# A change to a kernel

A Trainium2 kernel in raw Bass. Each change is traced through the code before it is run; then its result is given, and at the end why.

## The inputs

From the reference program:

~~~python
D_MODEL = 1024
BATCH = 1
SEQ = 256
DEPTH = 2
CTX_LEN = 256
GRID_W = 64
HEAD_DIM = 64
BRANCH_WIDTH = 512
N_BRANCH = 3
CONV_WIDTH = BRANCH_WIDTH
CONV_K = 3
NA_HEADS = BRANCH_WIDTH // HEAD_DIM
NA_WIDTH = NA_HEADS * HEAD_DIM
NA_ROWS_MAX = 8
NA_COLS = 16
NA_QCOL_BLOCK = 16
NA_KCOL_BLOCK = 32
SW_Q_HEADS = BRANCH_WIDTH // HEAD_DIM
SW_KV_HEADS = 2
SW_Q_WIDTH = SW_Q_HEADS * HEAD_DIM
SW_KV_WIDTH = SW_KV_HEADS * HEAD_DIM
SW_WINDOW = 128
SW_BLOCK = 128
ROPE_BASE = 10000.0
ROPE_AXIS_FREQS = HEAD_DIM // 4
N_EXPERTS = 16
EXPERT_FF = 1024
CAPACITY_FACTOR = 2
RMS_EPS = 1e-6
NEG = -1e30
IN_SPLITS = [CONV_WIDTH] * 3 + [NA_WIDTH] * 3 + [SW_Q_WIDTH, SW_KV_WIDTH, SW_KV_WIDTH] + [D_MODEL] * N_BRANCH
IN_WIDTH = 3 * CONV_WIDTH + 3 * NA_WIDTH + SW_Q_WIDTH + 2 * SW_KV_WIDTH + N_BRANCH * D_MODEL
kernel_name = 'hybrid_dit_conv_natten_swa_ec_moe'
_drawn_inputs = setup_inputs
def setup_inputs(seed: int = 0) -> dict:
    key = jax.random.key(seed)
    ks = jax.random.split(key, 19)
    D = D_MODEL
    def nrm(k, shape, scale):
        return jax.random.normal(k, shape, jnp.float32) * scale
    return {
        'x': nrm(ks[0], (BATCH, SEQ, D), 1.0),
        'c': nrm(ks[1], (BATCH, D), 1.0),
        'ctx': nrm(ks[2], (BATCH, CTX_LEN, D), 1.0),
        'c_ctx': nrm(ks[3], (D,), 1.0),
        'w_ada': nrm(ks[4], (DEPTH, D, 6 * D), 0.5 * D ** -0.5),
        'b_ada': nrm(ks[5], (DEPTH, 6 * D), 0.02),
        'g_mix': 1.0 + nrm(ks[6], (DEPTH, D), 0.02),
        'w_in': nrm(ks[7], (DEPTH, D, IN_WIDTH), D ** -0.5),
        'conv_w': nrm(ks[8], (DEPTH, CONV_K, CONV_WIDTH), CONV_K ** -0.5),
        'na_rpb': nrm(ks[9], (DEPTH, NA_HEADS, 2 * NA_ROWS_MAX - 1, 2 * NA_COLS - 1), 0.1),
        'sw_sink': nrm(ks[10], (DEPTH, SW_Q_HEADS), 0.5),
        'w_branch': nrm(ks[11], (DEPTH, N_BRANCH, BRANCH_WIDTH, D), BRANCH_WIDTH ** -0.5),
        'w_out': nrm(ks[12], (DEPTH, D, D), D ** -0.5),
        'g_ffn': 1.0 + nrm(ks[13], (DEPTH, D), 0.02),
        'w_router': nrm(ks[14], (DEPTH, D, N_EXPERTS), D ** -0.5),
        'w_exp_gate': nrm(ks[15], (DEPTH, N_EXPERTS, D, EXPERT_FF), D ** -0.5),
        'w_exp_up': nrm(ks[16], (DEPTH, N_EXPERTS, D, EXPERT_FF), D ** -0.5),
        'w_exp_down': nrm(ks[17], (DEPTH, N_EXPERTS, EXPERT_FF, D), EXPERT_FF ** -0.5),
        'g_final': 1.0 + nrm(ks[18], (D,), 0.02),
    }
def setup_inputs(seed=0):
    import zlib
    import numpy as np
    out = dict(_drawn_inputs(seed))
    spreads = {}
    factors = {'g_mix': 4.159, 'na_rpb': 45.019, 'sw_sink': 8.0, 'g_ffn': 5.275, 'g_final': 8.302}
    for name, (base, spread) in spreads.items():
        noise = np.random.default_rng([zlib.crc32(name.encode()), seed]).standard_normal(out[name].shape)
        drawn = base * np.exp(spread * noise) if base else spread * noise
        out[name] = __import__('jax').numpy.asarray(drawn.astype(out[name].dtype))
    for name, factor in factors.items():
        out[name] = (out[name] * factor).astype(out[name].dtype)
    return out
~~~

## The kernel

This version passes the check below. Parts that the changes do not touch are left out, as marked.

~~~python
from contextlib import ExitStack
import numpy as np
import concourse.bass as bass
from concourse import mybir
D = 1024
SEQ = 256
CTX = 256
TOK = SEQ + CTX
DEPTH = 2
GRID_W = 64
HD = 64
BW = 512
NE = 16
# ... lines 14 to 17 left out
NTT = TOK // 128
# ... lines 19 to 22 left out
SLOT = 4096
# ... lines 24 to 34 left out
NBLK = 3
# ... lines 36 to 83 left out
        self.bank = bank
        self.before = before
# ... lines 86 to 102 left out
        self.half = half
# ... lines 104 to 121 left out
        self.ns = ns
# ... lines 123 to 158 left out
class Plan:
# ... lines 160 to 174 left out
        self.sums = 0
# ... lines 176 to 185 left out
    def tile(self, act=False, dve=False, bank=None, counted=True):
# ... lines 187 to 189 left out
        if own:
            bank = self.turn % NBLK
# ... lines 192 to 213 left out
        before = [free] if free else [c for a, b, c in self.occupants if a < hi and lo < b]
# ... lines 215 to 235 left out
def make_plan():
# ... lines 237 to 292 left out
    def ada(l, c, loaded=None, buffer=0):
        def go():
            halves = loaded or [P.load([(0, (4, 512), ("w_ada", l, 512 * c, 512, 4 * r, 4))]) for r in range(2)]
            v, half = c // 2, c % 2
            mm = P.tile(dve=True)
# ... lines 298 to 309 left out
    def window_ada(l, c, pieces):
        mm = P.tile(act=True)
# ... lines 312 to 318 left out
    for l in range(DEPTH):
        P.layer = l
        last = l == DEPTH - 1
# ... lines 322 to 532 left out
        for p in range(KB):
# ... lines 534 to 537 left out
            sums = dpair(0, p)
# ... lines 539 to 541 left out
        for p in range(KB):
            nxt, atoms = qk("sw", p + 1) if p + 1 < KB else (None, [])
            sums = dpair(1, p)
            if last:
                mid = len(sums) // 2
                now = ((4,), (5, 6), (7,), (8,))[p]
                sums = sums[:mid] + [("call", ada(l, now[0]))] + sums[mid:] + [("call", ada(l, c)) for c in now[1:]]
# ... lines 549 to 604 left out
        ns = 1 if last else 2
# ... lines 606 to 720 left out
def hybrid_dit_kernel(nc, A, out):
# ... lines 722 to 728 left out
    with ctx:
# ... lines 730 to 740 left out
        R_X = region(16384)
        R_RING = region(NRING * 16384)
        R_HT = R_RING + 6 * 16384
        R_WS = region(8192 * NWS)
        R_MRG = region(16384)
        R_PT = region(12288)
        R_P = region(4096)
        R_BIAS = region(2048)
        R_GT = region(2048)
        R_QT = region(2048)
        R_VSW = region(2048)
        X = sb("X", [128, NTT, D], R_X)
# ... lines 753 to 780 left out
        FT = [sb(f"FT{i}", [128, TOK], R_P + 2048 * i) for i in range(2)]
# ... lines 782 to 788 left out
        XN = sb("XN", [128, NTT, D], R_MRG)
# ... lines 790 to 792 left out
        SQA = sb("SQA", [128, 512], R_BIAS)
# ... lines 794 to 811 left out
        STB = [sb(f"STB{i}", [128, SEQ], R_GT + 1024 * i) for i in range(2)]
        YE = sb("YE", [128, 512], R_WS + 18432)
        GF = sb("GF", [128, D], R_RING + 4 * SLOT)
        CONST = sb("CONST", [128, sum(CONST_W)], region(4 * sum(CONST_W)))
        at = [sum(CONST_W[:i]) for i in range(len(CONST_W) + 1)]
        IDENT = CONST[:, at[0]:at[1]]
# ... lines 818 to 835 left out
        SM = sb("SM", [128, 176], region(704))
        SS, VV, SD, RS, NW = (SM[:, 4 * i:4 * i + 4] for i in range(5))
# ... lines 838 to 848 left out
        SSP = SM[:, 112:128].rearrange("p (t i) -> p t i", i=4)
# ... lines 850 to 854 left out
        BANK = [ctx.enter_context(nc.psum_tensor(f"bank{i}", [128, 512], f32)) for i in range(8)]
        BLK, SB_, TB, PVB = BANK, BANK[3:5], BANK[5:7], BANK[7]
        GAB, UAB, XGB, HTB, YAB, SCB = BANK[0], BANK[1], BANK[2:4], BANK[4], BANK[5], BANK[6:8]
        LGB, LATE = BANK[7], BANK[4:7]
        def sem(name):
            return ctx.enter_context(nc.semaphore(name))
# ... lines 861 to 928 left out
        sc_ready = sem("sc_ready")
        x_added = sem("x_added")
        gf_in = sem("gf_in")
        gained = sem("gained")
        out_scaled = [sem(f"out_scaled{t}") for t in range(2)]
        dve_chain = sem("dve_chain")
        act_chain = sem("act_chain")
        zeroed = sem("zeroed")
        sem_named = {"dve_evicted": dve_evicted, "qk_ready": qk_ready, "mrg_ready": mrg_ready, "ht_ready": ht_ready, "pv_ready": pv_ready}
        w_in = [sem(f"w_in{j}") for j in range(NWIN)]
        expert_in = [sem(f"expert_in{j}") for j in range(max(NSL))]
# ... lines 940 to 945 stand in the diff
        def slot_pieces(l, i):
            j = ORDER[l][i]
            if j < NRING:
                return [ring[:, SLOT * j:SLOT * j + SLOT].rearrange("p (k n) -> p k n", k=4)]
            if j == NRING + 2:
                return [turned_rows[:], CONST[:, at[1]:at[1] + D].rearrange("p (k n) -> p k n", k=1)]
# ... lines 952 to 956 left out
            return ORDER[l][c % NSL[l]] == NRING + 1 and c + NSL[l] < NCH - 2
        def expert_row(l, c, k):
            pieces = slot_pieces(l, c % NSL[l])
            piece, r = [(piece, r) for piece in pieces for r in range(piece.shape[1])][k]
            return piece[:, r, :]
# ... lines 962 to 967 stand in the diff
        def released(t):
            return (dve_evicted, t.dve) if t.dve else (act_evicted, t.act)
        def source(ref):
            name, i, c0, n = ref[:4]
            a = A[name]
            if name == "w_branch":
                a = a.rearrange("l b k n -> (l b) k n")
            rows = slice(128 * ref[4], 128 * (ref[4] + ref[5])) if len(ref) > 4 else slice(None)
# ... lines 976 to 990 left out
        def x_tile(d, ntt):
            return X[:, 0:ntt, 128 * d:128 * d + 128]
        def bcast_rows(row):
            return bass.AP(tensor=row.tensor, offset=row.offset, ap=[[0, 128]] + list(row.ap))
        NCONST, NLATE = 10, DEPTH + 2
        block = ctx.enter_context(nc.Block())
        @block.sync
        def _(sp):
            sp.dma_start(IDENT, A["consts"][:, 0:128]).then_inc(const_in, 16)
            def load_expert(l, c, halves=None):
# ... lines 1001 to 1008 left out
                for i, to in enumerate(pieces):
# ... lines 1010 to 1013 left out
            for l in range(DEPTH + 1):
                for s in P.steps[l]:
                    if s.kind == "load":
# ... lines 1017 to 1020 left out
                        if s.chunk is P.chunks[1]:
                            sp.dma_start(X[:, 0:2, :], A["x"].rearrange("o (t p) d -> p (o t) d", p=128)).then_inc(x_in, 16)
                            sp.dma_start(X[:, 2:4, :], A["ctx"].rearrange("o (t p) d -> p (o t) d", p=128)).then_inc(ctx_in, 16)
                        if s.chunk is P.chunks[9]:
                            sp.dma_start(CONST[:, 128:], A["consts"][:, 128:]).then_inc(late_const_in, 16)
                            for l_ in range(DEPTH):
# ... lines 1027 to 1029 left out
                    elif s.kind == "gt2_bias":
                        sp.wait_ge(pv_ready, s.sets)
                        G = 2 * (s.l + 1)
                        rows, cols = 128 // G, D // G
# ... lines 1034 to 1051 left out
                    elif s.kind == "final":
                        sp.wait_ge(chunk_used, last_in_slot(DEPTH - 1, ORDER[DEPTH - 1].index(1)))
                        sp.dma_start(GF[:], bcast_rows(A["g_final"])).then_inc(gf_in, 16)
                        sp.wait_ge(out_scaled[0], 1)
                        sp.dma_start(out[0, 0:128, :], XN[:, 0, :]).then_inc(out_written, 16)
                        sp.wait_ge(out_written, 32)
        @block.gpsimd
        def _(pool):
# ... lines 1060 to 1068 left out
            pool.wait_ge(rpb_in, 16 * DEPTH)
# ... lines 1070 to 1075 left out
            pool.wait_ge(rpb_saved, 16 * DEPTH)
            for l in range(DEPTH):
                for s in P.steps[l]:
                    if s.kind == "bias":
# ... lines 1080 to 1082 left out
                        if l > waited_layer:
                            waited_layer = l
                            pool.wait_ge(x_added, ADD0[l])
# ... lines 1086 to 1126 left out
        def _(act):
            chain = [0]
            norms = [0]
            def link(ins):
                chain[0] += 1
                ins.then_inc(act_chain, 1)
                act.wait_ge(act_chain, chain[0])
            def norm(s):
                nc.scalar.activation(PRIME[:, 15 + norms[0]:16 + norms[0]], IDENT[:, 0:1], ACT.Sqrt)
                for i in range(s.ntt):
                    tt = i
                    if s.layer == DEPTH:
                        act.wait_ge(x_added, ADD0[DEPTH])
                    elif s.layer > 0:
                        tt = 2 * (i % 2) + i // 2
                        act.wait_ge(x_added, ADD0[s.layer] - ADDS[s.layer - 1] + 2 * (i + 1))
# ... lines 1143 to 1166 left out
            for l in range(DEPTH + 1):
                for s in P.steps[l]:
# ... lines 1169 to 1173 left out
                    elif kind == "split":
# ... lines 1175 to 1178 left out
                        elif s.layer and b.buffer == NWS - 1 and b.out == "ac" and b.i == NWS - 1:
                            act.wait_ge(x_added, ADD0[s.layer])
# ... lines 1181 to 1186 left out
                    elif kind == "presquare":
# ... lines 1188 to 1190 left out
                        for tt in range(s.ntt):
                            if s.d == 0:
                                part, junk = X[:, tt, 0:512], SQA[:]
                            else:
                                part, junk = X[:, tt, 512:768], SQA[:, 0:256]
# ... lines 1196 to 1200 left out
                    elif kind == "xt":
                        act.wait_ge(blk_ready, s.tile.ready)
                        nc.scalar.copy(XT[l][:, s.d, 0:SEQ * s.ns], BLK[s.tile.bank][:, 0:SEQ * s.ns]).then_inc(act_evicted, 1)
# ... lines 1204 to 1213 left out
                    elif kind == "done":
# ... lines 1215 to 1220 left out
                        elif b.out == "v":
                            if l == 0 and b.i == 1:
                                act.wait_ge(rpb_tiled, DEPTH)
# ... lines 1224 to 1280 left out
                    elif kind == "route":
# ... lines 1282 to 1286 left out
                        nc.scalar.activation(PRIME[:, 10 + l:11 + l], IDENT[:, 0:1], ACT.Exp)
                        act.wait_ge(dve_evicted, s.lt.dve)
                        nc.scalar.activation(AFF[:, :, 0:s.ns, :], AFF[:, :, 0:s.ns, :], ACT.Exp).then_inc(aff_exp, 1)
                        def late_bank(i):
                            a = s.early[i]
                            act.wait_ge(blk_ready, a.tile.ready)
                            nc.scalar.copy(MBW[l][i % 2][:], BLK[a.tile.bank][:]).then_inc(act_evicted, 1)
                        late_bank(0)
                        act.wait_ge(rs_ready, norms[0])
                        for tt in range(s.ns, s.ntt):
                            last = nc.scalar.activation(XN[:, tt, :], X[:, tt, :], ACT.Copy, scale=RS[:, tt:tt + 1])
# ... lines 1298 to 1302 left out
                    elif kind == "moe":
                        G = 2 if s.ns == 2 else 4
                        tw, nw = 128 // G, D // G
                        def keep(n):
                            for b in range(s.ns):
                                act.wait_ge(gathered, XG0[l] + s.ns * n + b + 1)
                                nc.scalar.copy(XG[b][:], XGB[b][:]).then_inc(xg_ready, 1)
                        keep(0)
                        for e in range(NE):
# ... lines 1312 to 1319 left out
                            hidt = HIDT[l][e % 2][:, :, 0:tw].rearrange("p (h c) t -> p c h t" if G == 2 else "p (c h) t -> p c h t", h=G)
                            nc.scalar.activation(hidt, HTB[:, 0:8 * tw].rearrange("p (c h t) -> p c h t", h=G, t=tw), ACT.Copy,
                                                 scale=0.5).then_inc(hidt_ready, 1)
                            act.wait_ge(gates_turned, e0 + 1)
                            nc.scalar.copy(STB[e % 2][:], HTB[:, 0:SEQ]).then_inc(stb_ready, 1)
# ... lines 1325 to 1339 stand in the diff
                        act.dma_start(out[0, 128:256, :], XN[:, 1, :]).then_inc(out_written, 16)
        @block.vector
        def _(dve):
            chain = [0]
            counts = dict(norm=0, route=0)
            def link(ins):
                chain[0] += 1
                ins.then_inc(dve_chain, 1)
                dve.wait_ge(dve_chain, chain[0])
# ... lines 1349 to 1352 left out
            def root(ntt):
                n = counts["norm"]
                nc.vector.tensor_scalar(VV[:, 0:ntt], SS[:, 0:ntt], 1.0 / D, EPS, ALU.mult, ALU.add).then_inc(var_ready, 1)
                dve.wait_ge(var_ready, n)
                dve.wait_ge(std_ready, n)
                link(nc.vector.reciprocal(RS[:, 0:ntt], SD[:, 0:ntt]))
                link(nc.vector.tensor_tensor(NW[:, 0:ntt], RS[:, 0:ntt], RS[:, 0:ntt], ALU.mult))
                link(nc.vector.tensor_tensor(NW[:, 0:ntt], NW[:, 0:ntt], VV[:, 0:ntt], ALU.mult))
                link(nc.vector.tensor_scalar(NW[:, 0:ntt], NW[:, 0:ntt], -0.5, 1.5, ALU.mult, ALU.add))
                nc.vector.tensor_tensor(RS[:, 0:ntt], RS[:, 0:ntt], NW[:, 0:ntt], ALU.mult).then_inc(rs_ready, 1)
                dve.wait_ge(rs_ready, n)
            def finish_modulation(s, turned, sums, reduced, natural=False):
                reduced(nc.vector.tensor_reduce(sums, turned, AX.X, ALU.add))
                m = MOD[:, s.l, s.v, 4 * s.half:4 * s.half + 4, :]
                c0, g0 = 48 * s.l + 8 * s.v + 4 * s.half, 96 + 8 * s.l + 4 * s.half
                bias, gain = COLS[:, c0:c0 + 4], COLS[:, g0:g0 + 4]
                ffn = COLS[:, C_FFN:NCOLS].rearrange("p (k r) -> p r k", r=NROW3)
                if natural:
                    m, gain = SCN[:, 4 * s.half:4 * s.half + 4, :], COLS[:, g0 + 16:g0 + 20]
                elif s.v in (SH2, SC2):
                    bias, gain = ffn[:, 4 * s.l + 2 * (s.v - SH2) + s.half, :], ffn[:, 8 + 2 * s.l + s.half, :]
                bias, gain = (v.unsqueeze(2).broadcast_to((128, 4, 2)) for v in (bias, gain))
                add = nc.vector.tensor_tensor(m, sums, bias, ALU.add)
                if s.v in (SH1, SH2):
                    add.then_inc(mod_ready, 1)
                elif s.v == GT1:
                    link(add)
                    nc.vector.tensor_scalar(m, m, 0.5, None, ALU.mult).then_inc(mod_ready, 1)
                else:
                    link(add)
                    link(nc.vector.tensor_scalar(m, m, 1.0, None, ALU.add))
                    nc.vector.tensor_tensor(m, m, gain, ALU.mult).then_inc(mod_ready, 1)
            def by_column(bank):
                return bank[:].rearrange("p (k j c) -> p k c j", k=4, j=4)[:, :, 0:2, :]
            for l in range(DEPTH + 1):
                for s in P.steps[l]:
                    kind = s.kind
                    if kind == "pre":
                        link(nc.vector.memset(CS[:], 0.0))
                        dve.wait_ge(act_evicted, s.tile.act)
                        link(nc.vector.scalar_tensor_tensor(T2, TC, 1.0, COLS[:, C_COND:C_CONV], ALU.add, ALU.mult))
                        nc.vector.tensor_scalar(CS[:, :, 0:2].rearrange("p k s -> p s k"), T2.rearrange("p (s k) -> p s k", s=2),
                                                0.5, None, ALU.mult).then_inc(cs_ready, 1)
# ... lines 1396 to 1401 left out
                    elif kind == "ada":
                        dve.wait_ge(blk_ready, s.tile.ready)
                        nc.vector.tensor_copy(MB[s.buffer][:], BLK[s.tile.bank][:]).then_inc(dve_evicted, 1)
                    elif kind == "ada2":
                        if s.v == GT2V:
# ... lines 1407 to 1409 left out
                            nc.vector.tensor_tensor(g2, BLK[s.out[0].bank][64 * s.half:64 * s.half + 64, :], g2, ALU.add).then_inc(dve_evicted, 1)
# ... lines 1411 to 1423 left out
                    elif kind == "trmod":
                        dve.wait_ge(act_evicted, s.tile.act)
                        link(nc.vector.tensor_copy(HH[:, s.k, :], FT[s.k % 2][:]))
                        nc.vector.tensor_tensor(HL[:, s.k, :], FT[s.k % 2][:], HH[:, s.k, :].bitcast(f32), ALU.subtract).then_inc(ht_ready, 1)
                    elif kind == "done":
# ... lines 1429 to 1433 left out
                        if b.out == "ax":
# ... lines 1435 to 1438 left out
                            nc.vector.tensor_tensor(U[:, b.i, 0:ns, 1:SEQ + 1], t[:, 0:b.n].rearrange("p (s t) -> p s t", s=ns),
                                                    AC[:, b.i, 0:b.n].rearrange("p (s t) -> p s t", s=ns), ALU.mult).then_inc(dve_evicted, 1)
                        elif b.out == "ab":
# ... lines 1442 to 1450 left out
                            nc.vector.tensor_tensor(ct, ct, t[:, 0:b.n].rearrange("p (s t) -> p s t", s=ns), ALU.mult).then_inc(dve_evicted, 1)
# ... lines 1452 to 1456 left out
                        elif b.out == "nq":
                            dve.wait_ge(act_evicted, b.tile.act)
                            nc.vector.scalar_tensor_tensor(QS[b.p % 2][:, 1, 0:b.n], t[:, 0:b.n], HD ** -0.5,
                                                           QS[b.p % 2][:, 0, 0:b.n].bitcast(f32), ALU.mult, ALU.subtract).then_inc(dve_evicted, 1)
# ... lines 1461 to 1463 left out
                        elif b.out == "br":
                            dve.wait_ge(act_evicted, b.gate.tile.act)
                            g, m = GT[:, 0:b.n], MRG[l][:, b.d, 0:b.n]
                            if b.i == 0:
                                nc.vector.scalar_tensor_tensor(m, g, 1.0, t[:, 0:b.n], ALU.add, ALU.mult).then_inc(dve_evicted, 1)
                            else:
                                nc.vector.scalar_tensor_tensor(g, g, 1.0, t[:, 0:b.n], ALU.add, ALU.mult).then_inc(dve_evicted, 1)
# ... lines 1471 to 1476 left out
                    elif kind == "finish":
                        b = s.blk
                        ns = b.n // SEQ
                        if b.out == "v":
                            dve.wait_ge(blk_ready, b.out_tile.ready)
                            dst = V[:, :, 128 * b.i:128 * b.i + 128] if b.i < KB else VS[:]
                            nc.vector.tensor_copy(dst, BLK[b.out_tile.bank][:].rearrange("p (t c) -> p t c", t=NTT)).then_inc(dve_evicted, 1)
# ... lines 1484 to 1491 left out
                        elif b.out == "out":
                            dve.wait_ge(blk_ready, b.out_tile.ready)
                            xs = x_tile(b.d, 2 * ns)
                            nc.vector.tensor_tensor(xs, xs, BLK[b.out_tile.bank][:, 0:b.n].rearrange("p (t c) -> p t c", t=2 * ns), ALU.add).then_inc(dve_evicted, 1)
# ... lines 1496 to 1511 left out
                    elif kind == "router_bias":
                        dve.wait_ge(blk_ready, s.tile.ready)
                        nc.vector.tensor_reduce(SUMJ[:], IDENT.rearrange("p (j r) -> p r j", j=4), AX.X, ALU.add).then_inc(summer_ready, 1)
                        nc.vector.tensor_copy(BR, BLK[s.tile.bank][:, 0:2 * NE].rearrange("p (q e) -> p q e", q=2)).then_inc(dve_evicted, 1)
                    elif kind == "score":
                        for x in s.pair:
# ... lines 1518 to 1523 left out
                            if x.qt < 2:
# ... lines 1525 to 1532 left out
                                nc.vector.tensor_reduce(NM[u2], MX[u2], AX.X, ALU.max, negate=True).then_inc(max_ready, 1)
                            elif x.br == "na":
                                if x.u >= 2:
                                    dve.wait_ge(turn_ready, x.u - 1)
                                nc.vector.tensor_reduce(NM[u2], sc[:, 0:CTX], AX.X, ALU.max, negate=True).then_inc(max_ready, 1)
                            else:
# ... lines 1539 to 1541 left out
                                nc.vector.tensor_scalar(NM[u2], MX[u2][:, 0:1], sink, -1.0, ALU.max, ALU.mult).then_inc(max_ready, 1)
                    elif kind == "normalise":
# ... lines 1544 to 1556 left out
                        nc.vector.tensor_scalar(PB[u2][:, 0:n], PB[u2][:, 0:n], RSM[u2], None, ALU.mult).then_inc(norm_ready, 1)
                    elif kind == "o_low":
# ... lines 1559 to 1561 left out
                        cols = slice(SEQ * st.grp, SEQ * st.grp + SEQ)
                        nc.vector.tensor_tensor(OL[l][ob][:, st.p, cols], PVB[:, 0:SEQ], OH[l][ob][:, st.p, cols].bitcast(f32), ALU.subtract).then_inc(o_ready, 1)
                    elif kind == "route":
# ... lines 1565 to 1568 left out
                        link(nc.vector.tensor_reduce(SS[:, 0:ntt], SSP[:, 0:ntt, :], AX.X, ALU.add))
# ... lines 1570 to 1572 left out
                        link(nc.vector.tensor_tensor(lt, BLK[s.lt.bank][:, 0:NE * ntt].rearrange("p (t e) -> p t e", e=NE),
                                                     RS[:, 0:ntt].unsqueeze(2).broadcast_to((128, ntt, NE)), ALU.mult))
                        lq = lt.rearrange("p (q j) e -> p q j e", j=2)
                        link(nc.vector.tensor_tensor(lq, lq, BR[:, 0:ns, :].unsqueeze(2).broadcast_to((128, ns, 2, NE)), ALU.add))
                        link(nc.vector.tensor_reduce(RMX[:, 0:ntt], lt, AX.X, ALU.max, negate=True))
# ... lines 1578 to 1583 left out
                        link(nc.vector.tensor_reduce(rs, aff, AX.X, ALU.add))
                        link(nc.vector.reciprocal(RSUM[:, 0:ntt], RSUM[:, 0:ntt]))
                        nc.vector.tensor_tensor(aff, aff, rs.unsqueeze(3).broadcast_to((128, 2, ns, NE)), ALU.mult).then_inc(aff_ready, 1)
                        R = NE * ns
                        dve.wait_ge(blk_ready, s.at.ready)
                        nc.vector.tensor_copy(WK[0:R, :], BLK[s.at.bank][0:R, 0:SEQ]).then_inc(dve_evicted, 1)
# ... lines 1590 to 1595 left out
                        nc.vector.tensor_tensor(CODE[0:R, :], CUM[0:R, :], MASK[0:R, :], ALU.mult).then_inc(code_ready, 1)
                        dve.wait_ge(blk_ready, s.code.ready)
                        nc.vector.tensor_copy(CODT[l][:, :, 0:ns, :].rearrange("p j s e -> p j (s e)"),
                                              BLK[s.code.bank][:, 0:64].rearrange("p (j r) -> p j r", j=2)[:, :, 0:R]).then_inc(dve_evicted, 1)
# ... lines 1600 to 1605 left out
                        for i, a in enumerate(s.early):
                            dve.wait_ge(late_turned, a.turned)
                            if a.v == GT2V:
                                if i == 0:
                                    dve.wait_ge(gt2_in, 32 + 64)
                                for c in range(2):
                                    rows = slice(64 * a.half + 32 * c, 64 * a.half + 32 * c + 32)
# ... lines 1613 to 1615 left out
                    elif kind == "moe":
                        G = 2 if s.ns == 2 else 4
                        tw, nw = 128 // G, D // G
                        adds, add0, xe0 = ADDS[l], ADD0[l], 2 * NPAIR * l
                        def scale(n):
                            for h in range(2):
# ... lines 1622 to 1624 left out
                                if s.ns == 2:
                                    got = XGB[h][:].rearrange("p (a e t) -> p a e t", a=8, e=2)
                                else:
                                    got = XGB[0][:].rearrange("p (a h e t) -> p h a e t", a=4, h=2, e=2)[:, h]
                                nc.vector.tensor_tensor(rows, got, sc.unsqueeze(2).unsqueeze(3).broadcast_to((128, 4 * s.ns, 2, CAP)), ALU.mult).then_inc(xe_scaled, 1)
# ... lines 1630 to 1636 stand in the diff
                            else:
                                parts = [(0, c) for c in range(4)]
                            for i, (tile, c) in enumerate(parts):
                                dve.wait_ge(sc_ready, a0 + i + 1)
                                if s.ns == 2:
                                    xs, ys = X[:, tile, 512 * c:512 * c + 512], banks[i][:]
                                else:
                                    xs, ys = X[:, 0:2, 256 * c:256 * c + 256], banks[i][:].rearrange("p (j n) -> p j n", j=2)
                                nc.vector.tensor_tensor(xs, xs, ys, ALU.add).then_inc(x_added, 1)
# ... lines 1646 to 1651 left out
                        def weigh(e):
# ... lines 1653 to 1655 left out
                            for j in range(2):
                                for q in range(s.ns):
                                    last = nc.vector.tensor_scalar(sg[:, j, :, q, :], SLOTS.unsqueeze(1).broadcast_to((128, G, CAP)), CODT[l][:, j, q, e:e + 1],
                                                                   AFF[:, j, q, e:e + 1], ALU.is_equal, ALU.mult)
# ... lines 1660 to 1663 left out
                        for e in range(NE):
# ... lines 1665 to 1668 left out
                            nc.vector.scalar_tensor_tensor(TH[l][:, 0:nw], TH[l][:, 0:nw], 1.0, GAB[:, 0:nw], ALU.add, ALU.mult).then_inc(silu_ready, 1)
# ... lines 1670 to 1674 left out
                            nc.vector.tensor_tensor(HID[l][:, 0:nw], TH[l][:, 0:nw], UAB[:, 0:nw], ALU.mult).then_inc(hid_ready, 1)
                            if e % 2 == 0 and n < NPAIR:
                                scale(n)
                                if n + 2 < NPAIR:
                                    pick(n + 2)
                        add_rows(NE - 2)
# ... lines 1681 to 1693 stand in the diff
            def open_tile(t):
                if t.before is not None:
                    sem_, v = released(t.before)
                    pe.wait_ge(sem_, v)
                return BLK[t.bank]
            def modulation(s, halves=(0, 1)):
                t = open_tile(s.tile) if 0 in halves else BLK[s.tile.bank]
                for kk in halves:
# ... lines 1702 to 1704 left out
                    for j in range(4):
                        last = mm(t[32 * j:32 * j + 32, :], CS[:, 4 * kk + j, :], w[:, j, :], start=kk == 0, stop=kk == 1,
                                  tile_position=(0, 32 * j))
# ... lines 1708 to 1710 left out
            for l in range(DEPTH):
                first_block = True
                for s in P.steps[l]:
                    kind = s.kind
                    if kind == "pre":
                        pe.wait_ge(const_in, 16 * NCONST)
                        t = open_tile(s.tile)
                        nc.tensor.transpose(t[:, 0:NROW1], ROWS[0:NROW1, 0, :], IDENT[0:NROW1, 0:NROW1])
                        nc.tensor.transpose(t[:, NROW1:C_FFN], ROWS[0:NROW2, 1, :], IDENT[0:NROW2, 0:NROW2])
                        for k in range(4):
                            last = nc.tensor.transpose(t[:, C_FFN + NROW3 * k:C_FFN + NROW3 * k + NROW3], ROWS3[:, k::4], IDENT[0:NROW3, 0:NROW3])
# ... lines 1722 to 1725 left out
                    elif kind == "xt":
                        pe.wait_ge(dve_evicted, s.blk.out_tile.dve)
                        t = open_tile(s.tile)
                        for tt in range(2 * s.ns):
                            last = nc.tensor.transpose(t[:, 128 * tt:128 * tt + 128], x_tile(s.d, 2 * s.ns)[:, tt, :], IDENT)
                        last.then_inc(blk_ready, 1)
                        xt_act = s.tile.act
                    elif kind == "logits":
# ... lines 1734 to 1737 left out
                        for j in range(4):
                            last = mm(LGB[32 * j:32 * j + 32, 0:n], WS2[:, 4 * s.d + j, :, :].rearrange("p q e -> p (q e)"), XT[l][:, 4 * s.d + j, 0:n],
                                      start=s.d == 0, stop=s.d == 1, tile_position=(0, 32 * j))
                        if s.d == 1:
                            last.then_inc(logits_ready, 1)
                    elif kind == "router_bias":
                        t = open_tile(s.tile)
                        for k in range(KD):
                            last = mm(t[:, 0:2 * NE], SLOTS[:, 0:1].broadcast_to((128, 128)), SHW[:, k, :, :].rearrange("p q e -> p (q e)"),
                                      start=k == 0, stop=k == KD - 1)
                        last.then_inc(blk_ready, 1)
                    elif kind == "ada2":
                        pe.wait_ge(dve_evicted, s.tile.dve)
                        if s.v == GT2V:
                            t = open_tile(s.out[0])
                            mm(t[:], SELB[:, 1, :], MB[s.buffer][:], start=True, stop=True).then_inc(blk_ready, 1)
                        else:
                            t = open_tile(s.out[0])
                            for k in range(4):
                                cols = slice(k, 512, 4) if s.v in (SH2, SC2) else slice(128 * k, 128 * k + 128)
# ... lines 1758 to 1794 left out
                    elif kind == "finish":
# ... lines 1796 to 1802 left out
                        elif b.out in ("sk", "sq"):
# ... lines 1804 to 1807 left out
                            mm(t[:, 0:SEQ], ROT, QT[:, 0:SEQ], start=True, stop=True).then_inc(rot_ready, 1)
                    elif kind == "score":
# ... lines 1810 to 1814 left out
                        for i, (qp, kp) in enumerate(((0, 0), (0, 1), (1, 0))):
                            for x in s.pair:
                                rows = slice(64 * x.hh, 64 * x.hh + 64)
                                k = KS[x.p % 2][rows, kp, k0:TOK] if x.br == "na" else dup[rows, kp, x.p // 2, k0:TOK]
                                last = mm(SB_[x.u % 2][:, 0:x.nk], QS[x.p % 2][rows, qp, q0:q0 + 128], k, start=i == 0, stop=i == 2,
                                          tile_position=(64 * x.hh, 0))
# ... lines 1821 to 1830 left out
                    elif kind == "pv":
# ... lines 1832 to 1836 left out
                        for c in range(n):
                            for hh in range(2):
# ... lines 1839 to 1841 left out
                                last = mm(PVB[64 * hh:64 * hh + 64, 0:SEQ], v, buf[:, hh, c, :], start=c == 0, stop=c == n - 1,
                                          tile_position=(0, 64 * hh))
                        last.then_inc(pv_ready, 1)
                    elif kind == "route":
# ... lines 1846 to 1874 left out
                        for j in range(2):
                            last = nc.tensor.transpose(t[:, 32 * j:32 * j + R], CODE[0:R, 128 * j:128 * j + 128], IDENT[0:R, 0:R])
                        last.then_inc(blk_ready, 1)
                    elif kind == "moe":
                        G = 2 if s.ns == 2 else 4
                        tw, nw = 128 // G, D // G
                        adds, add0, xg0, xe0 = ADDS[l], ADD0[l], XG0[l], 2 * NPAIR * l
                        xep = XEP[s.ns - 1]
                        def gather(n):
# ... lines 1884 to 1890 left out
                            if s.ns == 2:
                                parts = [[(XGB[h][64 * q:64 * q + 64, :], q, 2 * q, h, 64 * q) for q in range(2)] for h in range(2)]
                            else:
                                parts = [[(XGB[0][64 * h:64 * h + 64, :], 0, 0, h, 64 * h) for h in range(2)]]
                            for side in parts:
                                for j in range(2):
                                    for bank, q, tt, h, at_ in side:
                                        last = mm(bank, SELP[n % 2][:, j, q, :, :].rearrange("p e t -> p (e t)"), XN[:, tt + j, 512 * h:512 * h + 512],
                                                  start=j == 0, stop=j == 1, tile_position=(0, at_))
                                last.then_inc(gathered, 1)
                        def turn_rows(n):
                            for b in range(s.ns):
                                pe.wait_ge(xg_ready, xg0 + s.ns * n + b + 1)
                                for k in range(4):
                                    last = nc.tensor.transpose(XGB[b][:, 128 * k:128 * k + 128], XG[b][:, k::4], IDENT)
                                last.then_inc(xt_turned, 1)
                        def product(out_bank, stationary, c0, spread, rows=None, between=None):
                            for k in range(KD):
# ... lines 1909 to 1918 left out
                                for g in range(G):
                                    last = mm(out_bank[tw * g:tw * g + tw, 0:nw], stationary(k), w[:, g::G] if spread else w[:, nw * g:nw * g + nw],
                                              start=k == 0, stop=k == KD - 1, tile_position=(0, tw * g))
                                if k % 4 == 3:
                                    last.then_inc(chunk_used, 1)
                                elif k % 4 == 1 and by_halves(l, c):
                                    last.then_inc(half_used, 1)
                                if between:
                                    between(k)
                        def scatter(e, first, n):
                            e0, a0, banks = NE * l + e, add0 + adds * e, scatter_banks(e, s.ns)
# ... lines 1930 to 1935 stand in the diff
                                if s.ns == 2:
                                    j, q, c = i // 4, i // 2 % 2, i % 2
                                    rows = slice(64 * c + 32 * q, 64 * c + 32 * q + 32)
                                    last = mm(banks[i][:], STB[e % 2][rows, 128 * j:128 * j + 128], YE[rows, :], start=True, stop=True,
                                              tile_position=(64 * c + 32 * q, 0))
                                else:
                                    rows = slice(32 * i, 32 * i + 32)
                                    for j in range(2):
                                        last = mm(banks[i][:, 256 * j:256 * j + 256], STB[e % 2][rows, 128 * j:128 * j + 128], YE[rows, 0:256],
                                                  start=True, stop=True, tile_position=(32 * i, 0))
                                last.then_inc(sc_ready, 1)
# ... lines 1947 to 1956 left out
                        def turn_hidden(e):
# ... lines 1958 to 1961 left out
                            if 1 < e < NE - 1:
                                pe.wait_ge(x_added, add0 + adds * (e - 1))
                            for c in range(8 // G):
                                cols = slice(c, 512, 4) if G == 2 else slice(128 * c, 128 * c + 128)
                                last = nc.tensor.transpose(HTB[:, 128 * c:128 * c + 128], HID[l][:, cols], IDENT)
                            last.then_inc(hid_turned, 1)
                        def turn_gates(e):
# ... lines 1969 to 1971 left out
                            for j in range(2):
                                last = nc.tensor.transpose(HTB[:, 128 * j:128 * j + 128], SELG[l][:, j, :], IDENT)
                            last.then_inc(gates_turned, 1)
                        def down(e, between=None):
                            if NE * l + e:
                                pe.wait_ge(ye_ready, NE * l + e)
                            if 0 < e < NE - 1:
                                pe.wait_ge(x_added, add0 + adds * e)
# ... lines 1980 to 1982 left out
                        gather(0)
                        turn_rows(0)
                        for e in range(NE):
                            n = e // 2 + 1
                            product(GAB, chosen(e), GATE_AT[e], G == 4, e // 2 if e % 2 == 0 else None, scatter_between(e - 2) if e > 1 else None)
# ... lines 1988 to 1993 stand in the diff
                                down(e - 1, lambda k: turn_hidden(e) if k == 3 else None)
                            else:
                                turn_hidden(e)
                            turn_gates(e)
                        scatter(NE - 2, 0, 4)
                        down(NE - 1, scatter_between(NE - 2))
                        scatter(NE - 1, 0, adds)
# ... lines 2001 to 2020 left out
~~~

## The check

Each version is built for the chip and then run in the instruction-level simulator with its race detector on. The run must end, and the outputs must be finite and agree with the reference within bounds. A version can fail by a data race, a semaphore race, a deadlock, NaN or inf, wrong values, a read of memory that it has not written, or a refusal by the build. The simulator fills memory that was never written with NaN and refuses most reads of bytes that still belong to an earlier tile.

## Change 1, to the kernel above

~~~diff
--- before.py
+++ after.py
@@ -940,6 +940,7 @@
         tail_in = [sem(f"tail_in{j}") for j in range(8)]
         chunk_used = sem("chunk_used")
         half_used = sem("half_used")
+        first_quarters = sem("first_quarters")
         NS = [2] * (DEPTH - 1) + [1]
         ADDS = [4 * n for n in NS]
         ADD0 = [NE * sum(ADDS[:l]) for l in range(DEPTH + 1)]
@@ -962,6 +963,8 @@
         NPAIR = NE // 2
         XG0 = [NPAIR * sum(NS[:l]) for l in range(DEPTH + 1)]
         def scatter_banks(e, ns):
+            if ns == 1 and e >= NE - 2:
+                return [SCB[0], SCB[1], XGB[0], XGB[1]]
             if e < NE - 1:
                 return ([SCB[0], SCB[1]] + ([HTB, YAB] if e < NE - 2 else [GAB, UAB])) * ns
             return ([GAB, UAB, XGB[0], XGB[1], HTB, SCB[0], SCB[1], YAB] if ns == 2 else [GAB, UAB, XGB[0], XGB[1]])
@@ -1325,15 +1328,17 @@
                     elif kind == "final":
                         s.ntt = 2
                         nc.scalar.activation(PRIME[:, 15 + norms[0]:16 + norms[0]], IDENT[:, 0:1], ACT.Sqrt)
-                        for half in range(2):
-                            act.wait_ge(x_added, ADD0[DEPTH] - 2 + 2 * half)
-                            for t in range(2):
-                                last = nc.scalar.activation(FT[t][:], X[:, t, 512 * half:512 * half + 512], ACT.Square, accum_out=SSP[:, t, half:half + 1])
-                                if half == 0:
-                                    link(last)
+                        sums = scatter_banks(NE - 1, 1)
+                        for i, junk in enumerate((FT[0][:], FT[1][:], XN[:, 0, 0:512], XN[:, 0, 512:1024])):
+                            act.wait_ge(sc_ready, ADD0[DEPTH] - 3 + i)
+                            if i > 1:
+                                act.wait_ge(gained, i - 1)
+                            last = nc.scalar.activation(junk, sums[i][:], ACT.Square, accum_out=SSP[:, i // 2, i % 2:i % 2 + 1])
+                            if i < 3:
+                                link(last)
                         last.then_inc(sq_ready, 1)
                         root(s)
-                        act.wait_ge(gained, 1)
+                        act.wait_ge(gained, 2)
                         act.wait_ge(rs_ready, norms[0])
                         nc.scalar.activation(XN[:, 1, :], XN[:, 1, :], ACT.Copy, scale=RS[:, 1:2]).then_inc(out_scaled[1], 1)
                         act.wait_ge(out_scaled[1], 1)
@@ -1630,7 +1635,11 @@
                         def add_rows(e):
                             e0, a0 = NE * l + e, add0 + adds * e
                             dve.wait_ge(chunk_used, NCH * l + DOWN_AT[e] + 2)
+                            if s.ns == 1 and e == NE - 1:
+                                dve.wait_ge(sc_ready, a0)
                             nc.vector.tensor_tensor(YE[:, 0:nw], YAB[:, 0:nw], GT2[l][:, 0:nw], ALU.mult).then_inc(ye_ready, 1)
+                            if s.ns == 1 and e >= NE - 2:
+                                return
                             banks = scatter_banks(e, s.ns)
                             if s.ns == 2:
                                 parts = [(2 * q + j, c) for j in range(2) for q in range(2) for c in range(2)]
@@ -1681,13 +1690,19 @@
                         add_rows(NE - 1)
                     elif kind == "final":
                         counts["norm"] += 1
-                        dve.wait_ge(x_added, ADD0[DEPTH])
+                        sums = scatter_banks(NE - 1, 1)
+                        dve.wait_ge(sc_ready, ADD0[DEPTH])
                         dve.wait_ge(gf_in, 16)
-                        nc.vector.tensor_tensor(XN[:, 1, :], X[:, 1, :], GF[:], ALU.mult).then_inc(gained, 1)
+                        for half in range(2):
+                            cols = slice(512 * half, 512 * half + 512)
+                            nc.vector.tensor_tensor(XN[:, 1, cols], sums[2 + half][:], GF[:, cols], ALU.mult).then_inc(gained, 1)
                         dve.wait_ge(sq_ready, counts["norm"] - counts["route"])
                         link(nc.vector.tensor_tensor(SS[:, 0:2], SSP[:, 0:2, 0], SSP[:, 0:2, 1], ALU.add))
                         root(2)
-                        nc.vector.scalar_tensor_tensor(XN[:, 0, :], X[:, 0, :], RS[:, 0:1], GF[:], ALU.mult, ALU.mult).then_inc(out_scaled[0], 1)
+                        for half in range(2):
+                            cols = slice(512 * half, 512 * half + 512)
+                            last = nc.vector.scalar_tensor_tensor(XN[:, 0, cols], sums[half][:], RS[:, 0:1], GF[:, cols], ALU.mult, ALU.mult)
+                        last.then_inc(out_scaled[0], 1)
         @block.tensor
         def _(pe):
             mm = nc.tensor.matmul
@@ -1930,6 +1945,14 @@
                             if first == 0:
                                 pe.wait_ge(ye_ready, e0 + 1)
                                 pe.wait_ge(stb_ready, min(e0 + 2, NE * l + NE))
+                            if s.ns == 1 and e >= NE - 2:
+                                for i, j in ((0, 0), (2, 0), (1, 1), (3, 1), (1, 0), (3, 0), (0, 1), (2, 1)):
+                                    if (i, j) == (1, 0):
+                                        pe.wait_ge(first_quarters, 4 * (e - NE + 3))
+                                    last = mm(banks[2 * j + i // 2][:, 256 * (i % 2):256 * (i % 2) + 256], STB[e % 2][32 * i:32 * i + 32, 128 * j:128 * j + 128],
+                                              YE[32 * i:32 * i + 32, 0:256], start=False, stop=e == NE - 1 and i % 2 != j, tile_position=(32 * i, 0))
+                                    last.then_inc(sc_ready if i % 2 != j else first_quarters, 1)
+                                return
                             if a0 + first:
                                 pe.wait_ge(x_added, a0 + first)
                             for i in range(first, first + n):
@@ -1988,6 +2011,10 @@
                             if e % 2 == 0 and n < NPAIR:
                                 gather(n)
                             product(UAB, chosen(e), UP_AT[e], G == 4)
+                            if s.ns == 1 and e == NE - 1:
+                                pe.wait_ge(x_added, add0 + adds * (NE - 2))
+                                for i, bank in enumerate(scatter_banks(e, s.ns)):
+                                    mm(bank[:], IDENT, X[:, i // 2, 512 * (i % 2):512 * (i % 2) + 512], start=True, stop=False)
                             if e % 2 == 0 and n < NPAIR:
                                 turn_rows(n)
                             if e:
~~~

### Trace

1. Hunks, in order.
- H1: new semaphore `first_quarters`.
- H2: `scatter_banks` returns `[SCB[0], SCB[1], XGB[0], XGB[1]]` = banks 6, 7, 2, 3 for `ns == 1`, e = 14, 15.
- H3: ScalarE "final" squares those four banks, waiting on `sc_ready` and `gained`; junk outputs `FT[0]`, `FT[1]` and both halves of `XN[:, 0]`; the last `gained` wait becomes 2.
- H4: VectorE `add_rows` waits on `sc_ready` for e = 15 and returns before the adds for e = 14, 15 of the last layer.
- H5: VectorE "final" reads the banks instead of `X`, in halves; `gained` gets two increments.
- H6: TensorE `scatter` for e = 14, 15 accumulates eight row-tiled matmuls, `start=False`, incrementing `first_quarters` or `sc_ready`.
- H7: after `product(UAB, ...)` of e = 15, four identity matmuls seed the banks with `X`.

2. Constants. `NS = [2, 1]`, `ADDS = [8, 4]`, `ADD0 = [0, 128, 192]`. Last layer: `adds = 4`, `add0 = 128`; `a0` is 184 for e = 14 and 188 for e = 15. With H4, `x_added` ends at 128 + 4·14 = 184 instead of 192.

3. Does any wait still need `x_added` above 184?
- `turn_hidden`: `1 < e < NE - 1`, largest e = 14, value 128 + 4·13 = 180.
- `down`: `0 < e < NE - 1`, e = 14 gives 128 + 56 = 184, exactly the final value.
- H6 returns before `pe.wait_ge(x_added, a0 + first)`. H7 waits 184.
- The old waits at 190, 192 in the "final" blocks are removed. `norm` holds `act.wait_ge(x_added, ADD0[DEPTH])` for `s.layer == DEPTH`, but the printed "final" branch squares and calls `root(s)` itself and never calls `norm`.
The printed waits are all reachable.

4. How often does the H6 branch run for e = 14? The branch ignores `first` and `n`: every call of `scatter(14, ...)` issues all eight matmuls. The tail reads `scatter(NE - 2, 0, 4)`, then `down(NE - 1, scatter_between(NE - 2))`. The body of `scatter_between` is left out. The printed counts bound it: with `adds = 4`, `scatter(14, 0, 4)` already posts all four `sc_ready` increments of that expert in the passing code, and `banks` has only four entries for `ns == 1`, so a further call with `n > 0` has no bank to index. Whether a call with `n = 0` is made is not shown.

5. The pairs of H6. Bank is `banks[2*j + i//2]`, columns start at `256*(i%2)`.
- (0,0): bank 6, column 0; (2,0): bank 7, column 0; (1,1): bank 2, column 256; (3,1): bank 3, column 256. All have `i % 2 == j`, so they increment `first_quarters`.
- (1,0): bank 6, 256; (3,0): bank 7, 256; (0,1): bank 2, 0; (2,1): bank 3, 0. These increment `sc_ready`.
Quarter i of tile j covers features 256i to 256i+255, as in the old `X[:, 0:2, 256*c:...]`. H7 seeds `banks[i]` with tile `i // 2`, half `i % 2`, so `banks[2j + h]` is tile j, half h. The layouts agree, and H3 and H5 index `sums` the same way.

6. Row tiles in one bank. The Trainium skill, "PSUM — Partial Sum Buffer", states that different row tiles may not write one bank at the same time and that software must order them. Within each group of four the banks differ. Before (1,0) the wait is `first_quarters >= 4*(e - 13)`: 4 for e = 14, 8 for e = 15, the full count of that expert's first group. Between experts, bank 6 gets row tile 32 last for e = 14 and row tile 0 first for e = 15. H4 makes VectorE wait `sc_ready >= 188` before writing `YE` for e = 15, and `scatter(15, 0, ...)` waits `ye_ready >= 32`. That chain closes it, and also protects the reads of `YE` by scatter 14.

7. Written-bits. The seed uses `start=True` over each whole bank, 128 partitions by 512 columns, so every bit is set and the `start=False` matmuls add. Does another `start=True` hit banks 6, 7, 2, 3 later? At e = 15, n = 8 and e is odd, so `gather` and `turn_rows` are skipped. `product` writes GAB (0), UAB (1), YAB (5); the turns write HTB (4). `scatter(13)` uses banks 6, 7, 4, 5 and is passed to `product(GAB, ...)` of e = 15, ahead of the seed. No printed line clears the bits.

8. Seed against earlier readers. The wait `x_added >= 184` covers the adds of e = 13, which read banks 6, 7 and write `X`. Banks 2, 3: the last printed use is `scale(7)` on `XGB[0]` at e = 12, earlier on VectorE's FIFO than the adds of e = 13, and consumed by later products. `X` is not written again. Can 184 be reached at that point? `add_rows(13)` follows `down(13)` in trip 14 and scatter 13 in trip 15; the passing `down(14)` waits for the same 184 shortly afterwards. VectorE's order inside the loop is partly left out; the printed UAB multiply of e = 15 needs nothing issued after the seed. `IDENT` and `X` are both SBUF, output 512 fp32 columns, one bank: legal.

9. ScalarE and VectorE on the final banks. The same page states that two engines on one bank × quadrant collide even when both only read. `sc_ready` 189, 190, 191, 192 mark the last writes to banks 6, 7, 2, 3, and ScalarE waits `192 - 3 + i` = 189..192 for `sums[i]`, matching.
- Banks 2, 3: VectorE waits 192, reads bank 2 (`gained` 1), bank 3 (`gained` 2). ScalarE reads bank 2 after `gained >= 1`, bank 3 after `gained >= 2`. Ordered.
- Banks 6, 7: ScalarE reads them at i = 0, 1 with `link`; VectorE reads them after `sq_ready`, posted by i = 3.
While VectorE reads bank 2 or 3, ScalarE can only be on a different bank. Each VectorE instruction has one PSUM input.

10. Junk outputs. `XN[:, 0]` is written by ScalarE at i = 2, 3 and by VectorE after `sq_ready`; i = 2 is linked, i = 3 posts `sq_ready`. Its last reader is `gather(7)`, complete before `sc_ready` 191 since matmuls finish in order. `SSP[:, i//2, i%2]` fills the four entries that VectorE sums. `XN[:, 1]` is rescaled after `gained >= 2`. `out_scaled[0]` sits on the second half only; the two halves are disjoint and VectorE's queue is strict FIFO, so the first half has run before it.

11. Removed waits. `add_rows(14)` and `add_rows(15)` no longer read GAB and UAB, so nothing new touches banks 0, 1. `YAB` reuse by `down(15)` still waits `ye_ready >= 31`. `YE` for e = 14 overwrites what scatter 13 read; VectorE's waits on `sc_ready` up to 184 in `add_rows(13)` precede it.

12. Weighing. No printed line yields a certain fault. The riskiest new accesses are the row-tiled accumulations into shared banks, closed by `pe.wait_ge(first_quarters, 4 * (e - NE + 3))` and `dve.wait_ge(sc_ready, a0)`, and the shared reads of banks 2, 3, closed by `act.wait_ge(gained, i - 1)`. The open point is the unseen `scatter_between(NE - 2)`, since H6 ignores `n`. The forecast is a pass.

Verdict before the run: it passes the check (chance of passing: 70 in 100).

### Result

The version passed the check. It also gave the right result on a Trainium2 chip.

## Why change 1 passed

A near version failed with a data race:

~~~text
PsumBankConflict: PSUM bank conflict (core 0): Activation READ(bank2) and the earlier DVE READ(bank2) both use PSUM bank 2, partitions 0-31, and nothing orders them: the earlier instruction is DVE instruction #1728 and engine Activation is only synchronized with DVE instructions through #1727.
Prior Instruction I-6850 : DVE TensorTensor wait:S[gf_in]>=16 out=[dt.float32@XN_107_set+1024:[[4096, 128], [1, 512]]] in=[dt.float32@bank2_set:[[512, 128], [1, 512]], dt.float32@GF_149_set:[[1024, 128], [1, 512]]] op=AluOpType.mult 
[cut]
~~~

From that version to this one:

~~~diff
--- before.py
+++ after.py
@@ -1332,4 +1332,6 @@
                         for i, junk in enumerate((FT[0][:], FT[1][:], XN[:, 0, 0:512], XN[:, 0, 512:1024])):
                             act.wait_ge(sc_ready, ADD0[DEPTH] - 3 + i)
+                            if i > 1:
+                                act.wait_ge(gained, i - 1)
                             last = nc.scalar.activation(junk, sums[i][:], ACT.Square, accum_out=SSP[:, i // 2, i % 2:i % 2 + 1])
                             if i < 3:
@@ -1337,5 +1339,5 @@
                         last.then_inc(sq_ready, 1)
                         root(s)
-                        act.wait_ge(gained, 1)
+                        act.wait_ge(gained, 2)
                         act.wait_ge(rs_ready, norms[0])
                         nc.scalar.activation(XN[:, 1, :], XN[:, 1, :], ACT.Copy, scale=RS[:, 1:2]).then_inc(out_scaled[1], 1)
@@ -1694,6 +1696,5 @@
                         for half in range(2):
                             cols = slice(512 * half, 512 * half + 512)
-                            last = nc.vector.tensor_tensor(XN[:, 1, cols], sums[2 + half][:], GF[:, cols], ALU.mult)
-                        last.then_inc(gained, 1)
+                            nc.vector.tensor_tensor(XN[:, 1, cols], sums[2 + half][:], GF[:, cols], ALU.mult).then_inc(gained, 1)
                         dve.wait_ge(sq_ready, counts["norm"] - counts["route"])
                         link(nc.vector.tensor_tensor(SS[:, 0:2], SSP[:, 0:2, 0], SSP[:, 0:2, 1], ALU.add))
~~~

The final norm now reads the result from PSUM on two engines. `sums` is `[SCB[0], SCB[1], XGB[0], XGB[1]]`, banks 6, 7, 2, 3. The last TensorE writes bring `sc_ready` to 189, 190, 191, 192. VectorE waits for 192 and reads `sums[2 + half]`, bank 2 then bank 3. ScalarE squares bank 2 after 191 and bank 3 after 192. These `sc_ready` waits are on TensorE alone, so they do not order the two readers.

The rule comes from the Trainium skill, "PSUM — Partial Sum Buffer": two engines on one bank and quadrant collide even when both only read. The message enforces the same rule.

The line that keeps it right is `act.wait_ge(gained, i - 1)` for `i > 1`, paired with `.then_inc(gained, 1)` on each half: 1 after the bank 2 read, 2 after the bank 3 read. The later wait becomes `act.wait_ge(gained, 2)`.

The near version had no such wait and incremented `gained` once, after both halves. Its message names the pair: the Activation read of `bank2` against I-6850, the VectorE `TensorTensor` on `bank2_set` and `GF_149_set`. Bank 3 had the same gap by the code; the printed message does not show it. The passing kernel read `X` in SBUF at this place, so no bank was shared.

The trace in hindsight. Step 9 decided it: it found the two readers of banks 2 and 3 and the `gained` waits that order them; the bank 2 pair is the one that the near version's message names. Step 6 closed the row-tile writes.

Step 4 left `scatter_between(NE - 2)` open. A second call for e = 14 would issue the eight matmuls again and add that expert twice; the right values settle that the printed branch runs once. Step 8 rested on left-out lines for the release of banks 2 and 3 before the seed and for VectorE's loop order; the pass found no race or deadlock there. Step 3 covered only the printed `x_added` waits.

To carry over. When a change moves a value that both ScalarE and VectorE read from SBUF into PSUM, list the readers per bank and find a semaphore between the two readers. Both waiting on the matmul does not order them.
